# A change to a kernel

A Trainium2 kernel in raw Bass. Each change is traced through the code before it is run; then its result is given, and at the end why.

## The inputs

From the reference program:

~~~python
D_MODEL = 2048
BATCH = 1
SEQ = 256
DEPTH = 2
DEC_BATCH = 8
DEC_SEQ = 8
PAST_LEN = 2048
PAGE_SIZE = 128
N_MIXERS = 2
N_CONV_LAYERS = (DEPTH + 1) // 2
N_MLSTM_LAYERS = DEPTH // 2
CONV_WIDTH = 31
CONV_STATE = CONV_WIDTH - 1
N_HEADS = 8
DV_HEAD = D_MODEL // N_HEADS
DQK_HEAD = DV_HEAD // 2
CHUNK = 64
D_FF = -(-8 * D_MODEL // (3 * 256)) * 256
RMS_EPS = 1e-6
LN_EPS = 1e-5
kernel_name = 'hybrid_conformer_conv_mlstm_decoder_step'
_drawn_inputs = setup_inputs
def setup_inputs(seed: int = 0) -> dict:
    key = jax.random.key(seed)
    ks = iter(jax.random.split(key, 40))
    def nrm(shape, scale):
        return scale * jax.random.normal(next(ks), shape, jnp.float32)
    D = D_MODEL
    NC, NM = N_CONV_LAYERS, N_MLSTM_LAYERS
    HK = N_HEADS * DQK_HEAD
    HV = N_HEADS * DV_HEAD
    return {
        'x_prompt': nrm((BATCH, SEQ, D), 1.0),
        'x_sample': nrm((DEC_BATCH, DEC_SEQ, D), 1.0),
        'cache_conv': nrm((NC, DEC_BATCH, CONV_STATE, D), 0.5),
        'state_C': nrm((NM, DEC_BATCH, N_HEADS, DQK_HEAD, DV_HEAD), 0.3),
        'state_n': nrm((NM, DEC_BATCH, N_HEADS, DQK_HEAD), 0.3),
        'state_m': nrm((NM, DEC_BATCH, N_HEADS), 0.5),
        'conv_w_pw1': nrm((NC, D, 2 * D), D ** -0.5),
        'conv_b_pw1': nrm((NC, 2 * D), 0.02),
        'conv_w_dw': nrm((NC, CONV_WIDTH, D), CONV_WIDTH ** -0.5),
        'conv_b_dw': nrm((NC, D), 0.02),
        'conv_ln_g': 1.0 + nrm((NC, D), 0.05),
        'conv_ln_b': nrm((NC, D), 0.02),
        'conv_w_pw2': nrm((NC, D, D), D ** -0.5),
        'conv_b_pw2': nrm((NC, D), 0.02),
        'mlstm_w_q': nrm((NM, D, HK), D ** -0.5),
        'mlstm_w_k': nrm((NM, D, HK), D ** -0.5),
        'mlstm_w_v': nrm((NM, D, HV), D ** -0.5),
        'mlstm_w_o': nrm((NM, D, HV), D ** -0.5),
        'mlstm_w_i': nrm((NM, D, N_HEADS), D ** -0.5),
        'mlstm_b_i': -3.0 + nrm((NM, N_HEADS), 0.1),
        'mlstm_w_f': nrm((NM, D, N_HEADS), D ** -0.5),
        'mlstm_b_f': 3.0 + nrm((NM, N_HEADS), 0.1),
        'mlstm_g_norm': 1.0 + nrm((NM, HV), 0.05),
        'mlstm_w_out': nrm((NM, HV, D), HV ** -0.5),
        'ffn_w_gate': nrm((DEPTH, D, D_FF), D ** -0.5),
        'ffn_w_up': nrm((DEPTH, D, D_FF), D ** -0.5),
        'ffn_w_down': nrm((DEPTH, D_FF, D), D_FF ** -0.5),
        'norm_mix_pre': 1.0 + nrm((DEPTH, D), 0.05),
        'norm_mix_post': 1.0 + nrm((DEPTH, D), 0.05),
        'norm_ffn_pre': 1.0 + nrm((DEPTH, D), 0.05),
        'norm_ffn_post': 1.0 + nrm((DEPTH, D), 0.05),
    }
def setup_inputs(seed=0):
    import zlib
    import numpy as np
    out = dict(_drawn_inputs(seed))
    spreads = {}
    factors = {}
    for name, (base, spread) in spreads.items():
        noise = np.random.default_rng([zlib.crc32(name.encode()), seed]).standard_normal(out[name].shape)
        drawn = base * np.exp(spread * noise) if base else spread * noise
        out[name] = __import__('jax').numpy.asarray(drawn.astype(out[name].dtype))
    for name, factor in factors.items():
        out[name] = (out[name] * factor).astype(out[name].dtype)
    return out
~~~

## The kernel

This version passes the check below. Parts that the changes do not touch are left out, as marked.

~~~python
from contextlib import ExitStack
import concourse.bass as bass
from concourse import mybir
ALU = mybir.AluOpType
ACT = mybir.ActivationFunctionType
F32 = mybir.dt.float32
F32R = mybir.dt.float32r
P = 128
BIG = -1.0e30
AHEAD = 3
SLOTS = 4
BANKS = 4
class Phase:
    def __init__(self, name, units, groups, dmas):
        self.name, self.units, self.groups, self.dmas = name, units, groups, dmas
# ... lines 16 to 19 left out
    order = [Phase("pw1", C // 2, C // 2, 2), Phase("pw2", C // 2, C // 4, 2), *ups(0),
             Phase("qkv", C // 2, H, 3), Phase("o", C // 2, C // 4, 3), Phase("out", C // 2, C // 4, 2), *ups(1)]
    unit = group = landed = 0
    for p in order:
        p.unit0, p.group0, p.landed0 = unit, group, landed
# ... lines 25 to 41 left out
):
    _, TP, D = x_prompt.shape
    B, L, _ = x_sample.shape
    TS = B * L
    T = TP + TS
    C = D // P
    _, _, H, DK, DV = state_C.shape
    W = conv_w_dw.shape[1]
    TAIL = W - 1
# ... lines 51 to 56 left out
    UNSPLIT = ph["pw1"].units * ph["pw1"].groups
# ... lines 58 to 60 left out
    up_first = {"up0a": 0, "up0b": segs[0] // 2, "up1a": FC // 2, "up1b": FC // 2 + segs[0] // 2}
    seg_of = {"a": 0, "b": segs[0]}
    sq_no = {"pw2": 0, "down0b": 1, "out": 2, "down1b": 3}
    sq_preps = ["pw1", "up0a", "qkv", "up1a"]
    posts = ["up0a", "qkv", "up1a", "end"]
    POST_K = [3, 5, 7, 9]
# ... lines 67 to 72 stand in the diff
            return ctx.enter_context(nc.semaphore(name))
        at = [(nc.sbuf_base + 63) // 64 * 64]
        def sb(name, shape, dt=F32, place=None):
            size = 4
            for n in shape[1:]:
                size *= n
            where = at[0] if place is None else place[0]
            nxt = (where + size + 31) // 32 * 32
            if place is None:
                at[0] = nxt
            else:
                place[0] = nxt
            return nc.alloc_sbuf_tensor_at(name, list(shape), dt, offset=where)
        x = sb("x", [P, C, T])
        xh = sb("xh", [P, C, T], F32R)
        xl_at = at[0]
        xl = sb("xl", [P, C, T], F32R)
        xg = sb("xg", [P, C, T], place=[at[0] - 2 * C * T * 4])
        assert at[0] % 32 == 0 and (C * T * 4) % 32 == 0
# ... lines 92 to 99 stand in the diff
        shared_end = at[0]
        vrows = sb("vrows", [P, 2, P])
        n_wdw = W * C
        vcol = sb("vcol", [P, 2 * P + n_wdw])
        ident = sb("ident", [P, P])
        ones = sb("ones", [P, P])
        eps = sb("eps", [P, 2])
        rx = sb("rx", [P, T])
        rp = sb("rp", [P, T])
        root = sb("root", [P, T])
        sq = sb("sq", [P, 2, 2, T])
        acc = sb("acc", [P, T])
        accA = sb("accA", [P, T])
        accB = sb("accB", [P, T])
        acc2 = sb("acc2", [P, 2, T], place=[at[0] - 2 * T * 4])
        tA = sb("tA", [P, 2, T])
        tB_at = at[0]
        tB = sb("tB", [P, 2, T])
# ... lines 118 to 120 left out
        m0 = sb("m0", [H, B])
        mask_p = sb("mask_p", [P, TP])
        mask_s = sb("mask_s", [TS, TS])
        seg = sb("seg", [TS, B])
        assert at[0] <= nc.sbuf_usable_end, at[0]
        here = [shared_at]
# ... lines 127 to 140 stand in the diff
        WIN, LANES, WSLOTS = TAIL + L, TP // L + B, 3
        u_win = pair("u_win", WSLOTS, WIN * LANES)
        assert spare[0] <= xl_at + C * T * 4
        assert here[0] <= shared_end
        here = [shared_at]
        cell = lambda name, shape: sb(name, shape, place=here)
# ... lines 147 to 170 left out
        here = [shared_at]
# ... lines 172 to 177 left out
        here = [shared_at]
        y_rows = sb("y_rows", [P, 3, D], place=here)
        PS = ctx.enter_context(nc.psum_tensor("PS", [P, 8, 512], F32))
# ... lines 181 to 195 left out
        def vec(name, c, n=1):
            return vcol[:, bass.ds(c + v_at[name], n)]
        raw_in = [sem(f"raw_in{s}") for s in range(SLOTS)]
        hi_done, lo_done, units_used = sem("hi_done"), sem("lo_done"), sem("units_used")
        bank_done = sem("bank_done")
        banks_read = sem("banks_read")
        x_in = [sem("x_in0"), sem("x_in1")]
        vec_in, wdw_in, cache_in, gates_in, C0_in = (sem(n) for n in ("vec_in", "wdw_in", "cache_in", "gates_in", "C0_in"))
        consts_ready, vec_turned, vec_ready = sem("consts_ready"), sem("vec_turned"), sem("vec_ready")
        x_turned, cache_turned, cache_ready = sem("x_turned"), sem("cache_turned"), sem("cache_ready")
        prep_scaled, prep_front, prep_act = sem("prep_scaled"), sem("prep_front"), sem("prep_act")
        prep_sq, prep_hi, prep_lo, prep_sum = sem("prep_sq"), sem("prep_hi"), sem("prep_lo"), sem("prep_sum")
        pair_sum = sem("pair_sum")
        stat_sum, stat_root, stat_inv, ln_step = sem("stat_sum"), sem("stat_root"), sem("stat_inv"), sem("ln_step")
        sums_clear = sem("sums_clear")
        br_out, br_sq, br_acc = sem("br_out"), sem("br_sq"), sem("br_acc")
# ... lines 212 to 217 stand in the diff
        masks_ready, w_if_ready = sem("masks_ready"), sem("w_if_ready")
        head_rows, tables, scores, kv_turned = sem("head_rows"), sem("tables"), sem("scores"), sem("kv_turned")
        decay_in, decay_exp, qw_ready, qn_ready = sem("decay_in"), sem("decay_exp"), sem("qw_ready"), sem("qn_ready")
        kw_ready, kw_seq_ready, v_ready, prob_ready = sem("kw_ready"), sem("kw_seq_ready"), sem("v_ready"), sem("prob_ready")
        den_done, den_abs, den_max, den_inv, num_done = (sem(n) for n in ("den_done", "den_abs", "den_max", "den_inv", "num_done"))
        inter_done, inter_ready = sem("inter_done"), sem("inter_ready")
        hq_ready, hq_sq, hq_sum, hq_ln, hq_rs, hn_ready = (
            sem(n) for n in ("hq_ready", "hq_sq", "hq_sum", "hq_ln", "hq_rs", "hn_ready"))
        Cp_done, Cp_read, Cs_done, C_new, n_scaled, n_done = (
            sem(n) for n in ("Cp_done", "Cp_read", "Cs_done", "C_new", "n_scaled", "n_done"))
        o_gate = sem("o_gate")
        C_out, Cp_out, m_out, n_turned, n_copied, y_turned, y_copied, y_out, stored = (
            sem(n) for n in ("C_out", "Cp_out", "m_out", "n_turned", "n_copied", "y_turned", "y_copied", "y_out", "stored"))
        def landed(phase, k, s):
            return phase.landed0 + 16 * phase.dmas * (k + 1)
        def bank_of(group):
            return (group % 2) * BANKS
        def wait_bank(eng, p, g, m):
            if m < BANKS - 1:
                eng.wait_ge(bank_done, g * 3 + (3 * p.group0 + m + 1))
            else:
# ... lines 239 to 244 stand in the diff
            return g * 3 + sq_no[p.name] * 3 * (C // BANKS)
        def weight_dmas(p, g, j, slot):
            pair = lambda ap: ap.rearrange("(k p) n -> p k n", p=P)
            rows2 = lambda w, first: pair(w)[:, first:first + 2, :]
            half = BANKS // 2 * P
            if p.name == "pw1":
                w = rows2(conv_w_pw1[0], 2 * j)
# ... lines 252 to 261 left out
            else:
                w, first = {"pw2": (conv_w_pw2[0], 0), "o": (mlstm_w_o[0], 0), "out": (mlstm_w_out[0], 0)}.get(
# ... lines 264 to 273 left out
        def _(sp):
            for k in range(2):
                cols = slice(k * D // 2, (k + 1) * D // 2)
                for t in range(2):
                    sp.dma_start(x_rows[:, t, cols], x_prompt[0, t * P:(t + 1) * P, cols]).then_inc(x_in[k], 16)
                sp.dma_start(x_rows2[:, cols], x_sample.rearrange("b t d -> (b t) d")[:, cols]).then_inc(x_in[k], 16)
                if k == 0:
                    sp.wait_ge(vec_in, 16 * len(vec_dmas))
            def load(p, g, j, k_in_phase, n):
                slot = j % SLOTS if p.units % SLOTS == 0 else k_in_phase % SLOTS
                if p is ph["pw1"] or isinstance(n, int) and n < UNSPLIT + SLOTS:
                    if not isinstance(n, int) or n >= SLOTS:
# ... lines 286 to 292 stand in the diff
                first = 0
                if p.name in ("pw1", "pw2"):
# ... lines 295 to 304 stand in the diff
                for t in range(2):
                    sp.dma_start(y_prompt[0, t * P:(t + 1) * P, cols], y_rows[:, t, cols]).then_inc(y_out, 16)
                sp.dma_start(y_sample.rearrange("b t d -> (b t) d")[:, cols], y_rows[0:TS, 2, cols]).then_inc(y_out, 16)
            sp.wait_ge(y_out, 16 * 3 * (C // 4))
        @block.gpsimd
        def _(pool):
            g = nc.gpsimd
            g.memset(ident[:, :], 0.0).then_inc(consts_ready, 1)
# ... lines 313 to 350 left out
            last = g.affine_select(out=seg[:, :], in_=seg[:, :], compare_op=ALU.is_ge, fill=0.0, base=L - 1,
                                   pattern=[[L, B]], channel_multiplier=-1)
            last.then_inc(masks_ready, 1)
            pool.wait_ge(stat_root, 2)
            g.memset(accA[:, :], 0.0).then_inc(conv_sum, 1)
            g.memset(accB[:, :], 0.0).then_inc(conv_sum, 1)
            def conv_sums(c):
                pool.wait_ge(conv_sq, c + 1)
# ... lines 359 to 370 stand in the diff
            g.memset(keep_row[:, :], 1.0)
            g.memset(cut_row[:, :], 0.0).then_inc(masks_ready, 1)
            pool.wait_ge(masks_ready, 4)
            g.memset(keep_row[:, 0:1], 0.0)
            g.memset(keep_row[:, TP:T:L], 0.0)
            g.memset(cut_row[:, 0:1], BIG)
            g.memset(cut_row[:, TP:T:L], BIG).then_inc(masks_ready, 1)
            pool.wait_ge(row_dve, M_STEPS)
            with nc.allow_non_contiguous_dma(reason="64 stabilisers"):
                pool.dma_start(m_prompt.rearrange("l b h -> h (l b)"), m_row[:, TP - 1:TP]).then_inc(m_out, 16)
# ... lines 381 to 401 left out
        def window(p, w, split, before):
            fixed = isinstance(w, int)
            for j in range(p.units):
                for f in before.get(j, []):
                    f()
                k = j + AHEAD
                if p is ph["pw1"] and not (fixed and w * p.units + k >= UNSPLIT):
                    continue
                if fixed:
                    u = w * p.units + k
                    q, r = p, u
                    if u >= p.units * p.groups:
                        if p.name not in follows:
                            continue
                        q, r = follows[p.name], u - p.units * p.groups
                    split(q, r // SLOTS, (q.unit0 + r) % SLOTS, q.unit0 + r)
                else:
                    split(p, w * (p.units // SLOTS) + k // SLOTS, k % SLOTS, w * p.units + (p.unit0 + k))
            for f in before.get(p.units, []):
                f()
        @block.scalar
        def _(act):
            s = nc.scalar
            def split(p, quad, slot, n):
                act.wait_ge(raw_in[slot], landed(p, quad, slot))
                if not isinstance(n, int) or n >= UNSPLIT + SLOTS:
                    act.wait_ge(units_used, n - (SLOTS - 1))
                s.activation(hi[:, slot, :, :], raw[:, slot, :, :], ACT.Copy).then_inc(hi_done, 1)
            def stat(k, *pieces):
                act.wait_ge(stat_sum, k)
                for src, dst in pieces:
                    last = s.activation(dst, src, ACT.Sqrt, bias=eps[:, 0:1], scale=1.0 / D)
                    last.then_inc(stat_root, 1)
            def squares(p, local, group):
                b = bank_of(group)
                for m in range(BANKS):
                    chunk = local * BANKS + m
                    written = br_out if m < BANKS - 1 else banks_read
                    if p.name in ("pw2", "out"):
                        wait_bank(act, p, local, m)
                        if p.name == "pw2":
                            ins = s.activation(branch[:, chunk, :], PS[:, b + m, 0:T], ACT.Identity, bias=vec("b_pw2", chunk))
                        else:
                            ins = s.activation(branch[:, chunk, :], PS[:, b + m, 0:T], ACT.Copy)
# ... lines 446 to 449 left out
            def plain_out(p, local, group):
                wait_bank(act, p, local, BANKS - 1)
                b = bank_of(group)
                s.activation(branch[:, bass.ds(local * BANKS, BANKS), :], PS[:, bass.ds(b, BANKS), 0:T],
                             ACT.Copy).then_inc(banks_read, 1)
            def up_first_half(e):
                act.wait_ge(up_gate, e + 1)
                s.activation(tA[:, :, :], tA[:, :, :], ACT.Silu).then_inc(up_silu, 1)
            def up_second_half(e, chunk):
                act.wait_ge(up_prod, e + 1)
                s.activation(hh[:, bass.ds(chunk, 2), :], tB[:, :, :], ACT.Copy).then_inc(up_hi, 1)
            def glu(local):
                act.wait_ge(glu_in, local + 1)
# ... lines 463 to 479 stand in the diff
                    act.wait_ge(conv_step, conv_done(c))
                    if c >= 2:
                        act.wait_ge(conv_sum, 2 * c)
                    s.activation(sq[:, 0, i, :], branch[:, c, :], ACT.Square).then_inc(conv_sq, 1)
            def prep_square(name, j):
                if name != "pw1":
# ... lines 486 to 492 left out
            def prep(name, j):
                q = C // 2 * prep_no[name] + j
                if name in ("pw1", "up0a", "qkv", "up1a"):
                    layer_norm = {"pw1": "mix_pre0", "up0a": "ffn_pre0", "qkv": "mix_pre1", "up1a": "ffn_pre1"}[name]
                    act.wait_ge(prep_front, q + 1)
                    for c in (2 * j, 2 * j + 1):
                        last = s.activation((xg if name == "pw1" else xh)[:, c, :], x[:, c, :], ACT.Copy,
                                            scale=vec(layer_norm, c))
# ... lines 501 to 518 left out
            def preps(name, then=()):
                out = {j: [lambda j=j: prep(name, j)] for j in range(C // 2)}
                out[C // 2] = list(then)
                return out
# ... lines 523 to 534 left out
            first = ph["pw1"]
            def cache_turn(j):
                act.wait_ge(cache_turned, j + 1)
                for i in range(2):
                    last = s.activation(u_smp[:, 2 * j + i, :, 0:TAIL], PS[:, 4 + j % 4, i * B * TAIL:(i + 1) * B * TAIL].rearrange(
                        "p (b t) -> p b t", b=B), ACT.Copy)
                last.then_inc(cache_ready, 1)
            before = preps("pw1", [lambda: stat_rx(1, 0)])
            for j in range(C // 2):
# ... lines 544 to 575 stand in the diff
            def ffn(l, k_stat, prev):
                a, da, b, db = (ph[f"{n}{l}{s_}"] for s_ in "ab" for n in ("up", "down"))
                before = preps(f"up{l}a")
                bank = BANKS * ((a.group0 - 1) % 2)
                before[0] = [lambda: squares(prev, prev.groups - 1, a.group0 - 1),
                             lambda: stat(k_stat, (PS[:, bank, 0:T], root[:, :]))] + before[0]
                window(a, 0, split, before)
# ... lines 583 to 670 left out
        def _(dve):
            v = nc.vector
            done = [None]
            def split(p, quad, slot, n):
                dve.wait_ge(hi_done, n + (1 - UNSPLIT))
                v.tensor_tensor(lo[:, slot, :, :], raw[:, slot, :, :], hi[:, slot, :, :].bitcast(F32),
                                ALU.subtract).then_inc(lo_done, 1)
                done[0] = n + (1 - UNSPLIT)
            def fence():
                dve.wait_ge(lo_done, done[0])
            def wide(t, n=2):
                return t[:, :].rearrange("p (a t) -> p a t", a=1).broadcast_to([P, n, T])
# ... lines 683 to 695 left out
            def clear_acc():
                fence()
                v.memset(acc[:, :], 0.0).then_inc(br_acc, 1)
            def inverse(k, dst, src=None):
                dve.wait_ge(stat_root, ROOTS[k])
                v.reciprocal(dst[:, :], root[:, :]).then_inc(stat_inv, 1)
                dve.wait_ge(stat_inv, k)
# ... lines 703 to 723 left out
            def glu_out_part(local):
                for i in range(2):
                    c = local * 2 + i
                    dve.wait_ge(glu_sig, local * 2 + (i + 1))
                    v.scalar_tensor_tensor(out=u_prm[:, c, TAIL:TAIL + TP], in0=tA[:, i, 0:TP], scalar=vec("b_pw1", c),
                                           in1=tB[:, i, 0:TP], op0=ALU.add, op1=ALU.mult)
                    last = v.scalar_tensor_tensor(
# ... lines 731 to 734 left out
            def conv_taps(local, taps):
                if taps[0] == 0:
                    dve.wait_ge(u_laid, 2 * local + 2)
                for j in taps:
                    for i in range(2):
                        c = local * 2 + i
                        out, u = branch[:, c, :], u_win[:, c % WSLOTS, j * LANES:j * LANES + T]
                        w_j = vec("w_dw", c + j * C)
                        if j == 0:
                            v.tensor_scalar(out, u, w_j, vec("b_dw", c), ALU.mult, ALU.add).then_inc(conv_step, 1)
                        else:
                            dve.wait_ge(conv_step, local * (2 * W) + (2 * (j - 1) + i + 2))
# ... lines 747 to 752 stand in the diff
                glu_in_part(local, local)
# ... lines 754 to 759 stand in the diff
                if name == "pw1":
                    for c in (2 * j, 2 * j + 1):
                        dve.wait_ge(x_turned, c + 1)
                        last = v.tensor_copy(x[:, c, :], PS[:, 4 + c % 4, 0:T])
                    last.then_inc(prep_front, 1)
                elif name in ("up0a", "qkv", "up1a", "end"):
                    post = {"up0a": "mix_post0", "qkv": "ffn_post0", "up1a": "mix_post1", "end": "ffn_post1"}[name]
                    k = posts.index(name)
                    for n in ((0, 1) if j == 0 else (j + 1,) if j + 1 < C // 2 else ()):
                        pair = slice(2 * n, 2 * n + 2)
                        v.tensor_tensor(branch[:, pair, :], branch[:, pair, :], wide(rp), ALU.mult).then_inc(prep_scaled, 1)
                    dve.wait_ge(prep_scaled, C // 2 * k + j + 1)
                    for c in (2 * j, 2 * j + 1):
                        last = v.scalar_tensor_tensor(out=x[:, c, :], in0=branch[:, c, :], scalar=vec(post, c),
# ... lines 774 to 780 stand in the diff
                    dve.wait_ge(o_gate, j // 2 + 1)
                    v.tensor_tensor(hn[:, two, :], hn[:, two, :], branch[:, two, :], ALU.mult).then_inc(prep_front, 1)
            def pair_add(name, j):
                k = C // 2 * (sq_preps.index(name) - 1) + j
                dve.wait_ge(prep_sq, k + C // 2 + 1)
                if j == 0:
                    v.tensor_copy(acc2[:, :, :], sq[:, 0, :, :]).then_inc(pair_sum, 1)
# ... lines 788 to 790 left out
            def prep_back_part(name, j):
                k = C // 2 * prep_no[name] + j
                dve.wait_ge(prep_hi, k + 1)
                two = slice(2 * j, 2 * j + 2)
                if name in ("pw2", "out"):
                    src = sq[:, j % 2, :, :] if name == "pw2" else hn[:, two, :]
                    v.tensor_tensor(xl[:, two, :], src, xh[:, two, :].bitcast(F32), ALU.subtract).then_inc(prep_lo, 1)
                else:
                    pre = {"pw1": "mix_pre0", "up0a": "ffn_pre0", "qkv": "mix_pre1", "up1a": "ffn_pre1"}[name]
                    for c in (2 * j, 2 * j + 1):
                        last = v.scalar_tensor_tensor(out=xl[:, c, :], in0=x[:, c, :], scalar=vec(pre, c),
                                                      in1=xh[:, c, :].bitcast(F32), op0=ALU.mult, op1=ALU.subtract)
                    last.then_inc(prep_lo, 1)
            def preps(name, first=(), then=()):
                n = C // 2
                out = {j: [lambda j=j: prep_back_part(name, j)] if name != "pw1" else [] for j in range(n)}
                if name != "pw1":
                    for j in range(n):
                        out[max(0, j - 1)].insert(0 if j == 0 else len(out[j - 1]), lambda j=j: prep_front_part(name, j))
                if name == "qkv":
                    for j in range(n):
                        out.setdefault(j + 1, []).append(lambda j=j: pair_add(name, j))
                out[0] = list(first) + out[0]
                out[n] = out.get(n, []) + list(then)
                return out
# ... lines 816 to 821 left out
            first = ph["pw1"]
# ... lines 823 to 825 left out
            dve.wait_ge(vec_ready, 2)
            def zero_past():
                dve.wait_ge(x_turned, C)
                v.memset(u_prm[:, :, 0:TAIL], 0.0).then_inc(conv_step, 1)
            window(first, 0, split, preps("pw1", then=[zero_past, lambda: inverse(1, rx)]))
            p = first
# ... lines 832 to 856 stand in the diff
                with dve.Fori(start, p.groups - 1) as w:
                    done[0] = w * p.units + (p.unit0 + AHEAD - UNSPLIT)
                    window(p, w, split, make(w))
                w = p.groups - 1
                done[0] = w * p.units + (p.unit0 + AHEAD - UNSPLIT)
                window(p, w, split, make(w))
            looped(p, lambda w: squares_window(p, w))
            def ffn(l, k_inv, prev):
# ... lines 865 to 867 left out
                for up, down in ((a, da), (b, db)):
                    e0 = up_first[up.name]
                    def up_window(w):
                        group, e = w + (up.group0 - 1), w + (e0 - 1)
# ... lines 872 to 1044 left out
        def _(pe):
# ... lines 1046 to 1067 left out
            def group(p, g, before=None, single=False, rep=0):
                before = before or {}
                glob = g + p.group0
                rhs = (hh, hl) if p.name[:4] == "down" else (xh, xl)
                b = 0 if single else bank_of(glob)
                if not isinstance(g, int) or glob >= 2:
                    pe.wait_ge(banks_read, glob if single else glob - 1)
                for j in range(p.units):
                    for f in before.get(j, []):
                        f()
                    u = rep * p.units + j
                    n = g * p.units + (p.unit0 + j)
                    unit(p, b, j, u % SLOTS, g * (p.units // SLOTS) + j // SLOTS, n, *rhs)
                for f in before.get(p.units, []):
                    f()
            def phase(p, first=None, single=False):
                start = 0
                if first is not None:
                    group(p, 0, first, single)
                    start = 1
                with pe.Fori(start, p.groups) as g:
                    group(p, g, None, single)
            def sum_over_features(out, src, **kw_):
                return mm(out, ones[:, :], src, skip_group_check=True, **kw_)
# ... lines 1092 to 1113 left out
            def prep_windows(name, then=()):
                out = {j: [lambda j=j: wait_preps(name, j)] for j in range(C // 2)}
                out[C // 2] = list(then)
                return out
# ... lines 1118 to 1132 left out
            for k in range(4):
                n = min(P, n_wdw - k * P)
                ins = turn(PS[:, 1, k * P:k * P + n], wdw_rows[0:n, k, :], ident[0:n, 0:n])
            ins.then_inc(vec_turned, 1)
            def cache_turn(j):
# ... lines 1138 to 1142 left out
                half = B // 2 * TAIL
                for i in range(2):
                    c = 2 * j + i
                    for r in range(2):
                        ins = turn(PS[:, 4 + j % 4, (2 * i + r) * half:(2 * i + r + 1) * half], cache_rows[:, r, c * P:(c + 1) * P],
                                   ident[0:half, 0:half])
                ins.then_inc(cache_turned, 1)
            p = ph["pw1"]
            before = prep_windows("pw1", [lambda: stat_rx("pw1", 0)])
            for j in range(C // 2):
                before[j].append(lambda j=j: cache_turn(j))
            pe.wait_ge(vec_ready, 2)
# ... lines 1155 to 1181 stand in the diff
                group(a, 0, prep_windows(f"up{l}a"))
                group(a, 1, {C // 4 + 1: [lambda: stat_rx(f"up{l}a", a.group0)]})
                with pe.Fori(2, a.groups) as g:
                    group(a, g)
                def wait_h(up, j):
                    pe.wait_ge(h_ready, up_first[up.name] + j + 1)
                group(da, 0, {j: [lambda j=j: wait_h(a, j)] for j in range(da.units)})
# ... lines 1189 to 1197 left out
            def gates(j):
                if j == 0:
                    pe.wait_ge(w_if_ready, 2)
                for c in (2 * j, 2 * j + 1):
                    ins = mm(PS[0:40, 6, 0:T], w_if[:, c, :], x[:, c, :], start=(c == 0), stop=(c == C - 1), skip_group_check=True)
# ... lines 1203 to 1318 left out
    nl, _, tail, _ = inputs["cache_conv"].shape
# ... lines 1320 to 1335 left out
~~~

## The check

Each version is built for the chip and then run in the instruction-level simulator with its race detector on. The run must end, and the outputs must be finite and agree with the reference within bounds. A version can fail by a data race, a semaphore race, a deadlock, NaN or inf, wrong values, a read of memory that it has not written, or a refusal by the build. The simulator fills memory that was never written with NaN and refuses most reads of bytes that still belong to an earlier tile.

## Change 1, to the kernel above

~~~diff
--- before.py
+++ after.py
@@ -67,6 +67,7 @@
     ROOTS = [0, 2, 3, 4, 6, 7, 9, 10, 12, 13]
     LN_VAR = 3
     M_STEPS = 10
+    PE_TAPS = [8, 20]
     ctx = ExitStack()
     with ctx:
         def sem(name):
@@ -92,8 +93,12 @@
         branch_at = [at[0]]
         branch = sb("branch", [P, C, T])
         raw = sb("raw", [P, SLOTS, 2, 512])
+        hi_at = at[0]
         hi = sb("hi", [P, SLOTS, 2, 512], F32R)
+        lo_at = at[0]
         lo = sb("lo", [P, SLOTS, 2, 512], F32R)
+        diags_a = sb("diags_a", [P, 16, P], place=[hi_at + SLOTS * 1024 * 2])
+        diags_b = sb("diags_b", [P, 16, P], place=[lo_at + SLOTS * 1024 * 2])
         shared_at = at[0]
         hh = sb("hh", [P, segs[0], T], F32R)
         hl = sb("hl", [P, segs[0], T], F32R)
@@ -127,14 +132,16 @@
         u_smp = sb("u_smp", [P, C, B, TAIL + L], place=here)
         u_rows_at = here[0]
         cache_rows = sb("cache_rows", [B // 2 * TAIL, 2, D], place=here)
-        u_rows = sb("u_rows", [TS, 2, D], place=[u_rows_at])
+        u_spare = [u_rows_at]
+        u_rows = sb("u_rows", [TS + TAIL, D], place=u_spare)
+        u_new = sb("u_new", [P, C, TS + TAIL], place=u_spare)
+        assert u_spare[0] <= here[0]
         u_prm_at = here[0]
         u_prm = sb("u_prm", [P, C, TAIL + TP], place=here)
         x_rows2 = sb("x_rows2", [TS, D], place=[u_prm_at])
         assert here[0] <= shared_end
         x_rows = sb("x_rows", [P, 2, D], place=[branch_at[0]])
         wdw_rows = sb("wdw_rows", [P, 4, P], place=here)
-        u_new = sb("u_new", [P, C, TS], place=here)
         assert here[0] <= shared_end
         spare = [xl_at]
         pair = lambda name, *shape: sb(name, [P, *shape], place=spare)
@@ -212,6 +219,9 @@
         up_gate, up_silu, up_prod, up_hi, h_ready = (sem(n) for n in ("up_gate", "up_silu", "up_prod", "up_hi", "h_ready"))
         glu_in, glu_sig, u_laid, conv_step, conv_sq, conv_sum = (
             sem(n) for n in ("glu_in", "glu_sig", "u_laid", "conv_step", "conv_sq", "conv_sum"))
+        diag_ready, tail_u, tail_mm, tail_step, tail_out = (
+            sem(n) for n in ("diag_ready", "tail_u", "tail_mm", "tail_step", "tail_out"))
+        mean_sum, mean_sq = sem("mean_sum"), sem("mean_sq")
         u_packed, u_turned, u_copied, u_out = sem("u_packed"), sem("u_turned"), sem("u_copied"), sem("u_out")
         gate_mm, row_dve, row_act, row_turned, row_cols, n0_turned = (
             sem(n) for n in ("gate_mm", "row_dve", "row_act", "row_turned", "row_cols", "n0_turned"))
@@ -239,6 +249,17 @@
                 eng.wait_ge(units_used, g * p.units + (p.unit0 + p.units))
         def conv_done(c):
             return (c // 2) * (2 * W) + (2 * W + c % 2)
+        def diag(d):
+            return (diags_a if d < 16 else diags_b)[:, d % 16, :]
+        def tail_taps(i):
+            first = sum(PE_TAPS[:i])
+            return [(first + n, W - PE_TAPS[i] + n) for n in range(PE_TAPS[i])]
+        def tail_weights(j, slot):
+            quads = raw[:, slot, :, :].rearrange("p k (r n) -> p (k r) n", r=2)
+            w = conv_w_pw1[0].rearrange("(k p) n -> p k n", p=P)[:, 4 * (j % 4):4 * (j % 4) + 4, :]
+            col = (C - 2 + j // 4) * P
+            yield quads[:, :, 0:P], w[:, :, col:col + P]
+            yield quads[:, :, P:2 * P], w[:, :, D + col:D + col + P]
         def acc_count(p, g, m):
             return g * BANKS + (sq_no[p.name] * (C + 1) + 1 + m)
         def out_count(p, g):
@@ -286,7 +307,7 @@
                         sp.wait_ge(units_used, n - (SLOTS - 1))
                 else:
                     sp.wait_ge(lo_done, n - (SLOTS - 1 + UNSPLIT))
-                for dst, src in weight_dmas(p, g, j, slot):
+                for dst, src in (tail_weights(j, slot) if isinstance(g, str) else weight_dmas(p, g, j, slot)):
                     sp.dma_start(dst, src).then_inc(raw_in[slot], 16)
             for p in phases:
                 per = 1 if p.units % SLOTS == 0 else 2
@@ -295,10 +316,13 @@
                     for j in range(p.units):
                         load(p, 0, j, j, p.unit0 + j)
                     first = 1
-                with sp.Fori(first, p.groups // per) as it:
+                with sp.Fori(first, p.groups // per - (p.name == "pw1")) as it:
                     for r in range(per):
                         for j in range(p.units):
                             load(p, it * per + r, j, r * p.units + j, it * (per * p.units) + (p.unit0 + r * p.units + j))
+                if p.name == "pw1":
+                    for j in range(p.units):
+                        load(p, "tail", j, j, UNSPLIT - p.units + j)
             for k in range(C // 4):
                 cols = slice(512 * k, 512 * (k + 1))
                 sp.wait_ge(y_copied, 3 * (k + 1))
@@ -359,12 +383,12 @@
                 pool.wait_ge(conv_sum, 2 * c + 2)
                 g.tensor_tensor(accA[:, :], accA[:, :], branch[:, c, :], ALU.add).then_inc(conv_sum, 1)
                 g.tensor_tensor(accB[:, :], accB[:, :], sq[:, 0, c % 2, :], ALU.add).then_inc(conv_sum, 1)
-            for c in range(C):
+            for c in range(C - 2):
                 conv_sums(c)
-            pool.wait_ge(u_copied, 2 * C // 4)
+            pool.wait_ge(u_copied, C // 4)
             for b in range(B):
-                pool.dma_start(conv_sample[0, b, TAIL - L:TAIL, :], u_rows[b * L:(b + 1) * L, 0, :]).then_inc(u_out, 16)
-            pool.dma_start(conv_prompt[0, 0, :, :], u_rows[0:TAIL, 1, :]).then_inc(u_out, 16)
+                pool.dma_start(conv_sample[0, b, TAIL - L:TAIL, :], u_rows[b * L:(b + 1) * L, :]).then_inc(u_out, 16)
+            pool.dma_start(conv_prompt[0, 0, :, :], u_rows[TS:TS + TAIL, :]).then_inc(u_out, 16)
             pool.wait_ge(prep_front, C // 2 * prep_no["qkv"] + 1)
             pool.dma_start(C0[:, :, :], state_C[0, :, 0, :, :].rearrange("b k v -> k b v")).then_inc(C0_in, 16)
             g.memset(qw_seq[:, :, :], 0.0)
@@ -463,17 +487,29 @@
                 for i in range(2):
                     s.activation(tB[:, i, :], tB[:, i, :], ACT.Sigmoid,
                                  bias=vec("b_pw1", local * 2 + (C + i))).then_inc(glu_sig, 1)
+            def glu_one(i):
+                act.wait_ge(glu_in, C // 2 + i)
+                s.activation(tB[:, i, :], tB[:, i, :], ACT.Sigmoid, bias=vec("b_pw1", 2 * C - 2 + i)).then_inc(glu_sig, 1)
+            def lay_window(c):
+                if c >= WSLOTS:
+                    act.wait_ge(conv_step, conv_done(c - WSLOTS))
+                grid = u_win[:, c % WSLOTS, :].rearrange("p (t l) -> p t l", l=LANES)
+                past = bass.AP(tensor=u_prm, offset=c * (TAIL + TP), ap=[[C * (TAIL + TP), P], [1, WIN], [L, TP // L]])
+                s.activation(grid[:, :, 0:TP // L], past, ACT.Copy)
+                s.activation(grid[:, :, TP // L:LANES], u_smp[:, c, :, :].rearrange("p b t -> p t b"),
+                             ACT.Copy).then_inc(u_laid, 1)
             def lay_windows(local):
                 act.wait_ge(banks_read, local + 1)
                 for i in range(2):
-                    c = local * 2 + i
-                    if c >= WSLOTS:
-                        act.wait_ge(conv_step, conv_done(c - WSLOTS))
-                    grid = u_win[:, c % WSLOTS, :].rearrange("p (t l) -> p t l", l=LANES)
-                    past = bass.AP(tensor=u_prm, offset=c * (TAIL + TP), ap=[[C * (TAIL + TP), P], [1, WIN], [L, TP // L]])
-                    s.activation(grid[:, :, 0:TP // L], past, ACT.Copy)
-                    s.activation(grid[:, :, TP // L:LANES], u_smp[:, c, :, :].rearrange("p b t -> p t b"),
-                                 ACT.Copy).then_inc(u_laid, 1)
+                    lay_window(local * 2 + i)
+            def lay_diags():
+                for i in range(2):
+                    for d, j in tail_taps(i):
+                        s.activation(diag(d), ident[:, :], ACT.Copy, scale=vec("w_dw", C - 2 + i + j * C)).then_inc(diag_ready, 1)
+            def tail_square(i):
+                act.wait_ge(tail_out, i + 1)
+                act.wait_ge(conv_sum, 2 * (C - 2 + i))
+                s.activation(sq[:, 0, i, :], branch[:, C - 2 + i, :], ACT.Square).then_inc(conv_sq, 1)
             def conv_squares(local):
                 for i in range(2):
                     c = local * 2 + i
@@ -544,32 +580,42 @@
                 before[j].append(lambda j=j: cache_turn(j))
             window(first, 0, split, before)
             p = first
-            for w in range(1, p.groups - 1):
+            for w in range(1, p.groups):
                 glu(w - 1)
                 lay_windows(w - 1)
                 if w > 1:
                     conv_squares(w - 2)
-            w = p.groups - 1
-            window(p, w, split, {0: [lambda: glu(w - 1), lambda: lay_windows(w - 1), lambda: conv_squares(w - 2)]})
+                if w == p.groups - 2:
+                    lay_diags()
             p = ph["pw2"]
-            def u_copies():
-                act.wait_ge(banks_read, p.group0)
-                for b in range(B):
-                    last = s.activation(u_new[:, :, b * L:(b + 1) * L], u_smp[:, :, b, TAIL:TAIL + L], ACT.Copy)
-                last.then_inc(u_packed, 1)
-                for half in range(2):
-                    for k in range(C // 4):
-                        act.wait_ge(u_turned, half * (C // 4) + k + 1)
-                        n = TS if half == 0 else TAIL
-                        bank = (k + BANKS * (1 - half) + BANKS * (p.group0 % 2)) % 8
-                        s.activation(u_rows[0:n, half, 512 * k:512 * (k + 1)], PS[0:n, bank, :], ACT.Copy).then_inc(u_copied, 1)
-            def ln_root():
-                act.wait_ge(ln_step, LN_VAR)
-                s.activation(root[:, :], root[:, :], ACT.Sqrt, bias=eps[:, 1:2]).then_inc(stat_root, 1)
+            glu_one(0)
+            act.wait_ge(tail_u, 1)
+            lay_window(C - 2)
+            for j in range(2):
+                split(p, 0, j, p.unit0 + j)
+            conv_squares(first.groups - 2)
+            glu_one(1)
+            act.wait_ge(banks_read, first.groups)
+            lay_window(C - 1)
+            for b in range(B):
+                s.activation(u_new[:, :, b * L:(b + 1) * L], u_smp[:, :, b, TAIL:TAIL + L], ACT.Copy)
+            s.activation(u_new[:, :, TS:TS + TAIL], u_prm[:, :, TP:TP + TAIL], ACT.Copy).then_inc(u_packed, 1)
+            tail_square(0)
+            tail_square(1)
+            act.wait_ge(ln_step, 1)
+            s.activation(tA[:, 1, :], tA[:, 0, :], ACT.Square).then_inc(mean_sq, 1)
+            act.wait_ge(ln_step, LN_VAR)
+            s.activation(root[:, :], root[:, :], ACT.Sqrt, bias=eps[:, 1:2]).then_inc(stat_root, 1)
+            def u_copy(k):
+                act.wait_ge(u_turned, k + 1)
+                s.activation(u_rows[:, 512 * k:512 * (k + 1)], PS[0:TS + TAIL, 4 + k, :], ACT.Copy).then_inc(u_copied, 1)
+            def split_third():
+                act.wait_ge(tail_mm, 2)
+                split(p, 0, 2, p.unit0 + 2)
             before = preps("pw2")
-            before[0] = [lambda: glu(first.groups - 1), lambda: lay_windows(first.groups - 1),
-                         lambda: conv_squares(first.groups - 2), u_copies,
-                         lambda: conv_squares(first.groups - 1), ln_root] + before[0]
+            before[0] = before[0] + [split_third]
+            for k in range(C // 4):
+                before[k + 1] = before[k + 1] + [lambda k=k: u_copy(k)]
             window(p, 0, split, before)
             for w in range(1, p.groups):
                 window(p, w, split, {0: [lambda: squares(p, w - 1, w + (p.group0 - 1))]})
@@ -747,6 +793,55 @@
                             v.scalar_tensor_tensor(out=out, in0=u, scalar=w_j, in1=out, op0=ALU.mult,
                                                    op1=ALU.add).then_inc(conv_step, 1)
             LATE = 5
+            def tail_glu_in(i):
+                dve.wait_ge(units_used, UNSPLIT - 4 * (1 - i))
+                v.tensor_tensor(tA[:, i, :], PS[:, BANKS + 2 * i, 0:T], rx[:, :], ALU.mult)
+                v.tensor_tensor(tB[:, i, :], PS[:, BANKS + 2 * i + 1, 0:T], rx[:, :], ALU.mult).then_inc(glu_in, 1)
+            def tail_glu_out(i):
+                c = C - 2 + i
+                dve.wait_ge(glu_sig, c + 1)
+                v.scalar_tensor_tensor(out=u_prm[:, c, TAIL:TAIL + TP], in0=tA[:, i, 0:TP], scalar=vec("b_pw1", c),
+                                       in1=tB[:, i, 0:TP], op0=ALU.add, op1=ALU.mult)
+                last = v.scalar_tensor_tensor(
+                    out=u_smp[:, c, :, TAIL:TAIL + L], in0=tA[:, i, TP:T].rearrange("p (b t) -> p b t", b=B),
+                    scalar=vec("b_pw1", c), in1=tB[:, i, TP:T].rearrange("p (b t) -> p b t", b=B),
+                    op0=ALU.add, op1=ALU.mult)
+                last.then_inc(banks_read if i else tail_u, 1)
+            def tail_tap(i, j):
+                c = C - 2 + i
+                out, u = branch[:, c, :], u_win[:, c % WSLOTS, j * LANES:j * LANES + T]
+                if j == 0:
+                    dve.wait_ge(u_laid, c + 1)
+                    v.tensor_scalar(out, u, vec("w_dw", c), vec("b_dw", c), ALU.mult, ALU.add).then_inc(tail_step, 1)
+                else:
+                    dve.wait_ge(tail_step, i * (W - PE_TAPS[0]) + j)
+                    v.scalar_tensor_tensor(out=out, in0=u, scalar=vec("w_dw", c + j * C), in1=out, op0=ALU.mult,
+                                           op1=ALU.add).then_inc(tail_step, 1)
+            def tail_join(i):
+                c = C - 2 + i
+                dve.wait_ge(tail_mm, i + 1)
+                dve.wait_ge(tail_step, i * (W - PE_TAPS[0]) + W - PE_TAPS[i])
+                v.tensor_tensor(branch[:, c, :], branch[:, c, :], PS[:, i, 0:T], ALU.add).then_inc(tail_out, 1)
+            def conv_tail():
+                g = C // 2 - 1
+                conv_taps(g - 1, range(0, W - LATE))
+                tail_glu_in(0)
+                conv_taps(g - 1, range(W - LATE, W - LATE + 1))
+                tail_glu_out(0)
+                conv_taps(g - 1, range(W - LATE + 1, W))
+                taps = W - PE_TAPS[0]
+                for j in range(2):
+                    tail_tap(0, j)
+                tail_glu_in(1)
+                for j in range(2, 5):
+                    tail_tap(0, j)
+                tail_glu_out(1)
+                for j in range(5, taps):
+                    tail_tap(0, j)
+                for j in range(W - PE_TAPS[1]):
+                    tail_tap(1, j)
+                tail_join(0)
+                tail_join(1)
             def conv_group(local):
                 if local:
                     conv_taps(local - 1, range(0, W - LATE))
@@ -754,6 +849,9 @@
                 glu_out_part(local)
                 if local:
                     conv_taps(local - 1, range(W - LATE, W))
+            def less_mean(j):
+                two = slice(2 * j, 2 * j + 2)
+                v.tensor_tensor(branch[:, two, :], branch[:, two, :], wide(tA[:, 0, :]), ALU.subtract).then_inc(ln_step, 1)
             def prep_front_part(name, j):
                 q = C // 2 * prep_no[name] + j
                 two = slice(2 * j, 2 * j + 2)
@@ -774,7 +872,8 @@
                                                       in1=x[:, c, :], op0=ALU.mult, op1=ALU.add)
                     last.then_inc(prep_front, 1)
                 elif name == "pw2":
-                    v.tensor_tensor(branch[:, two, :], branch[:, two, :], wide(tA[:, 0, :]), ALU.subtract).then_inc(ln_step, 1)
+                    if j:
+                        less_mean(j)
                     dve.wait_ge(ln_step, LN_VAR + j + 1)
                     v.tensor_tensor(branch[:, two, :], branch[:, two, :], wide(rp), ALU.mult).then_inc(prep_front, 1)
                 elif name == "out":
@@ -832,25 +931,24 @@
             dve.wait_ge(cache_ready, C // 2)
             for w in range(1, p.groups):
                 conv_group(w - 1)
-            w = p.groups - 1
+            conv_tail()
             done[0] = None
-            window(p, w, split, {})
             p = ph["pw2"]
-            def last_conv():
-                g = first.groups - 1
-                conv_group(g)
-                conv_taps(g, range(W))
-            def ln_stats():
-                b = BANKS * ((p.group0 - 1) % 2)
-                dve.wait_ge(stat_sum, 2)
-                v.tensor_scalar(tA[:, 0, :], PS[:, b, 0:T], 1.0 / D, None, ALU.mult).then_inc(ln_step, 1)
-                dve.wait_ge(ln_step, 1)
-                v.tensor_tensor(tA[:, 1, :], tA[:, 0, :], tA[:, 0, :], ALU.mult).then_inc(ln_step, 1)
-                dve.wait_ge(ln_step, 2)
-                v.scalar_tensor_tensor(out=root[:, :], in0=PS[:, b + 1, 0:T], scalar=1.0 / D, in1=tA[:, 1, :],
-                                       op0=ALU.mult, op1=ALU.subtract).then_inc(ln_step, 1)
-                inverse(2, rp)
-            window(p, 0, split, preps("pw2", first=[last_conv, ln_stats], then=[lambda: clear_acc()]))
+            split(p, 0, 0, p.unit0)
+            dve.wait_ge(mean_sum, 1)
+            v.tensor_scalar(tA[:, 0, :], PS[:, 2, 0:T], 1.0 / D, None, ALU.mult).then_inc(ln_step, 1)
+            dve.wait_ge(stat_sum, 2)
+            dve.wait_ge(mean_sq, 1)
+            dve.wait_ge(ln_step, 1)
+            v.scalar_tensor_tensor(out=root[:, :], in0=PS[:, 3, 0:T], scalar=1.0 / D, in1=tA[:, 1, :],
+                                   op0=ALU.mult, op1=ALU.subtract).then_inc(ln_step, LN_VAR - 1)
+            less_mean(0)
+            inverse(2, rp)
+            before = preps("pw2", then=[lambda: clear_acc()])
+            before[0] = [lambda: prep_front_part("pw2", 0), lambda: split(p, 0, 1, p.unit0 + 1),
+                         lambda: prep_front_part("pw2", 1), lambda: prep_back_part("pw2", 0),
+                         lambda: split(p, 0, 2, p.unit0 + 2)]
+            window(p, 0, split, before)
             def squares_window(p, w):
                 return {0: [lambda: add_squares(p, w - 1)]}
             def looped(p, make, start=1):
@@ -1155,27 +1253,53 @@
             group(p, 0, before)
             pe.wait_ge(cache_ready, C // 2)
             group(p, 1)
-            with pe.Fori(2, p.groups) as g:
+            with pe.Fori(2, p.groups - 1) as g:
                 group(p, g)
+            g = p.groups - 1
+            pe.wait_ge(banks_read, g - 1)
+            for j in range(p.units):
+                slot, half = j % SLOTS, j // 4
+                pe.wait_ge(raw_in[slot], landed(p, g * 2 + half, slot))
+                quads = raw[:, slot, :, :].rearrange("p k (r n) -> p (k r) n", r=2)
+                for m in range(2):
+                    for kk in range(4):
+                        k = 4 * (j % 4) + kk
+                        ins = mm(PS[:, BANKS + 2 * half + m, 0:T], quads[:, kk, m * P:(m + 1) * P], xg[:, k, :],
+                                 start=k == 0, stop=k == C - 1, skip_group_check=True)
+                    if j == p.units - 1 and m == 0:
+                        ins.then_inc(bank_done, BANKS - 1)
+                ins.then_inc(units_used, 1)
             p = ph["pw2"]
+            pe.wait_ge(banks_read, p.group0 - 1)
+            pe.wait_ge(diag_ready, sum(PE_TAPS))
+            for i in range(2):
+                c = C - 2 + i
+                pe.wait_ge(u_laid, c + 1)
+                for d, j in tail_taps(i):
+                    ins = mm(PS[:, i, 0:T], diag(d), u_win[:, c % WSLOTS, j * LANES:j * LANES + T],
+                             start=j == W - PE_TAPS[i], stop=j == W - 1, skip_group_check=True)
+                ins.then_inc(tail_mm, 1)
+            pe.wait_ge(conv_sum, 2 * (C - 2) + 2)
+            sum_over_features(PS[:, 2, 0:T], accA[:, :], start=True, stop=False)
+            sum_over_features(PS[:, 3, 0:T], accB[:, :], start=True, stop=False)
+            pe.wait_ge(tail_out, 1)
+            sum_over_features(PS[:, 2, 0:T], branch[:, C - 2, :], start=False, stop=False)
+            pe.wait_ge(conv_sq, C - 1)
+            sum_over_features(PS[:, 3, 0:T], sq[:, 0, 0, :], start=False, stop=False)
+            pe.wait_ge(tail_out, 2)
+            sum_over_features(PS[:, 2, 0:T], branch[:, C - 1, :], start=False, stop=True).then_inc(mean_sum, 1)
+            pe.wait_ge(conv_sq, C)
+            sum_over_features(PS[:, 3, 0:T], sq[:, 0, 1, :], start=False, stop=True).then_inc(stat_sum, 1)
             pe.wait_ge(banks_read, p.group0)
             pe.wait_ge(u_packed, 1)
-            for half in range(2):
-                for k in range(C // 4):
-                    bank = (k + BANKS * (1 - half) + BANKS * (p.group0 % 2)) % 8
-                    for i in range(4):
-                        c = 4 * k + i
-                        if half == 0:
-                            ins = turn(PS[0:TS, bank, i * P:(i + 1) * P], u_new[:, c, :], ident[:, :])
-                        else:
-                            ins = turn(PS[0:TAIL, bank, i * P:(i + 1) * P], u_prm[:, c, TP:TP + TAIL], ident[:, :])
-                    ins.then_inc(u_turned, 1)
-            pe.wait_ge(conv_sum, 2 * C + 2)
-            pe.wait_ge(u_copied, C // 2)
-            b = BANKS * ((p.group0 - 1) % 2)
-            sum_over_features(PS[:, b, 0:T], accA[:, :], start=True, stop=True)
-            sum_over_features(PS[:, b + 1, 0:T], accB[:, :], start=True, stop=True).then_inc(stat_sum, 1)
-            phase(p, prep_windows("pw2"))
+            for k in range(C // 4):
+                for i in range(4):
+                    ins = turn(PS[0:TS + TAIL, 4 + k, i * P:(i + 1) * P], u_new[:, 4 * k + i, :], ident[:, :])
+                ins.then_inc(u_turned, 1)
+            group(p, 0, prep_windows("pw2"))
+            pe.wait_ge(u_copied, C // 4)
+            with pe.Fori(1, p.groups) as g:
+                group(p, g)
             def ffn(l, no):
                 a, da, b_, db = (ph[f"{n}{l}{s_}"] for s_ in "ab" for n in ("up", "down"))
                 stat_post(no, a.group0)
~~~

### Trace

1. Hunks in order.
 - `PE_TAPS = [8, 20]`.
 - `diags_a`, `diags_b` laid over the upper halves of `hi` and `lo`.
 - `u_rows` becomes [94, D]; `u_new` [P, 16, 94] moves behind it, over `cache_rows`.
 - New semaphores `diag_ready`, `tail_u`, `tail_mm`, `tail_step`, `tail_out`, `mean_sum`, `mean_sq`.
 - Helpers `diag`, `tail_taps`, `tail_weights`.
 - SP: pw1's loop is one group shorter, followed by a "tail" group.
 - Pool: sums over 14 chunks, `u_copied` wait 4, new `u_rows` rows.
 - ACT: `glu_one`, `lay_window`, `lay_diags`, `tail_square`, a straight-line tail, `u_copy`, `split_third`.
 - DVE: `conv_tail`, `less_mean`, early splits, reordered pw2 preps.
 - PE: last pw1 group by hand on banks 4-7, taps on banks 0 and 1, sums on banks 2 and 3, packed transposes on banks 4-7.

2. Placement. With C=16, T=320, W=31, LANES=40, `hi` has 4 slots of 4096 bytes. Offset `SLOTS * 1024 * 2` = 8192 is slot 2; 16 diagonals × 512 bytes fill slots 2 and 3 exactly. The other 12 lie in `lo` slots 2 and 3. `u_rows` takes 8192 bytes and `u_new` 16·94·4 = 6016, together 14208, under the 16384 of `cache_rows`. ACT passed every `cache_turned` wait before writing `u_new`, so the PE reads of `cache_rows` are over. Any other reader is in omitted lines.

3. SP tail loads. The loop covers groups 1..6, then n = 56..63, slots 0..3 twice, waiting for `units_used` n-3 = 53..60. Each unit issues two DMAs, so a slot reaches 16·2·16 = 512, which is pw2's `landed0`. PE waits `landed(p, 14 or 15, slot)` = 480 or 512. Unit j carries row chunks 4(j%4)..+3 and columns of chunk 14 + j//4 plus their D-shifted partners; the PE index `k = 4 * (j % 4) + kk` matches. The counts agree.

4. PE tail on banks 4-7. `pe.wait_ge(banks_read, g - 1)` is 6, meaning group 5's banks were read. Units 0..3 write banks 4,5; units 4..7 write 6,7. DVE waits `units_used` 60, then 64. `bank_done` gains 3 once, giving 24, the base pw2 expects. Can a wait see the middle of that increment? Remaining waits are at most 21 for pw1 and at least 25 for pw2, so no. DVE reads 4,5 while PE writes 6,7, separate banks.

5. GLU counts. `glu_in` is 7 after local 6, then 8 and 9; `glu_one(i)` waits 8+i. `glu_sig` goes 14 → 15 → 16; `tail_glu_out` waits c+1 = 15, 16. Its last instruction raises `tail_u`, then `banks_read` to 8. ACT waits on both before windows 14 and 15.

6. Windows. Chunk 14 uses slot 2 after `conv_done(11)` = 373; chunk 15 uses slot 0 after `conv_done(12)` = 434. Total `conv_step` is 1 + 62·7 = 435, so both are met. Chunk 13 is in slot 1, untouched. Does anything overwrite `u_win` while PE reads it? It shares `xl`, first written by DVE `prep_back_part("pw2", 0)`, after `tail_join` waited `tail_mm` 2.

7. Taps. i=0: PE 23..30, DVE 0..22. i=1: PE 11..30, DVE 0..10. Diagonals 0..7 and 8..27, 28 in all, equal to the `diag_ready` wait. Starts are j=23 and 11, stops j=30. Each DVE tap waits for its predecessor; joins wait 23 and 34. Weight data in `vcol` was already read by DVE behind `vec_ready` 2, and ACT has since waited on DVE. A diagonal is its own transpose, so `lhsT.T @ rhs` scales each partition.

8. Bank use 0-3. PE waits `banks_read` 7, so group 6 is read. Banks 0 and 1 hold taps, 2 and 3 hold sums. The two open sums are in different banks, hence different zero regions by the Trainium skill page "PSUM — Partial Sum Buffer". DVE reads bank 0 with PE at bank 1 or beyond. pw2 group 0 rewrites 0-3 only after its first prep, which DVE finishes after reading all four.

9. Sums. Pool reaches `conv_sum` 2 + 28 = 30, the PE wait. `tail_square(0)` needs 28 (chunk 12 summed), `tail_square(1)` needs 30. `conv_sq` ends at 16, with PE waiting 15 and 16. Chunks 14 and 15 are added by matmul from `branch` and `sq`, so each feature is counted once.

10. Statistics. `ln_step`: 1 after the mean, 3 after the variance, 4 after `less_mean(0)`; front(0) waits 4, and front(j) adds one and waits 4+j. ACT squares `tA[:, 0, :]` into `tA[:, 1, :]` after `ln_step` 1; DVE's last read of that half preceded `banks_read` 8. The DVE combination waits `mean_sq` and takes one PSUM input. `stat_root` becomes 3 = `ROOTS[2]`. `less_mean(0)` alters `branch` after `stat_sum` 2, when PE, Pool and ACT are finished with it.

11. Splits against diagonals. Units 64 and 65 touch slots 0 and 1 only. Unit 66 on ACT follows `tail_mm` 2; DVE follows `hi_done` 3; unit 67 comes in the window after both. `hi_done` order is 1,2,3,4 on ACT, with DVE asking for the same values. `lo_done` 1 frees raw slot 0 for unit 68. This closes the new overlay.

12. Deadlock run. ACT: glu_one(0), `tail_u`, window 14, two splits (raw freed by PE alone), squares 12 and 13, glu_one(1). DVE meanwhile needs `glu_sig` 15, `u_laid` 15 and `glu_sig` 16, each produced in that chain, and `units_used` 64, which PE raises. ACT then needs `tail_out`, for which DVE needs `tail_mm`, for which PE needs `u_laid` 16, already issued. No cycle appears.

13. State output. PE waits `banks_read` 8 and `u_packed`, transposes 94 columns into banks 4-7; ACT copies each to `u_rows`; Pool waits 4 and stores rows 0..63 and 64..93. PE waits `u_copied` 4 before group 1 reuses banks 4-7. DMA count is still nine. `xh` over `xg` is written after `units_used` 64.

14. Increments larger than one on compute (`LN_VAR - 1`, `BANKS - 1`): the Trainium skill overview lists compute semaphores as incrementing by 1. No printed line of the passing kernel does otherwise, so a small doubt about a builder restriction stays.

15. Weighing: no certain fault was found. The riskiest access is the diagonals inside `hi`/`lo` slots 2 and 3, closed by `act.wait_ge(tail_mm, 2)` in `split_third`. Residual doubt lies with the multi-step increments and omitted waiters. The forecast is a pass.

Verdict before the run: it passes the check (chance of passing: 82 in 100).

### Result

The version passed the check. It also gave the right result on a Trainium2 chip.

## Why change 1 passed

A near version failed with a data race:

~~~text
PsumBankConflict: PSUM bank conflict (core 0): Activation READ(PS) and the earlier DVE READ(PS) both use PSUM bank 2, partitions 0-31, and nothing orders them: the earlier instruction is DVE instruction #542 and engine Activation is only synchronized with DVE instructions through #540.
Prior Instruction I-5657 : DVE TensorScalarPtr wait:S[mean_sum]>=1 out=[dt.float32@tA_74_set:[[640, 128], [1, 320]]] in=[dt.float32@PS_set+1024:[[4096, 128], [1, 320]], 0.00048828125] op0=AluOpType.mult reverse0=False op1=AluOpType.bypass reverse1=False apply_transpose=False is_tensor_scalar_addr=False is_scalar_tensor_tensor=False is_tensor_tensor_scan=False negate_second_output=False  update:S[ln_step]++1
[cut]
~~~

From that version to this one:

~~~diff
--- before.py
+++ after.py
@@ -603,6 +603,6 @@
             tail_square(0)
             tail_square(1)
-            act.wait_ge(mean_sum, 1)
-            s.activation(tA[:, 1, :], PS[:, 2, 0:T], ACT.Square, scale=1.0 / D).then_inc(mean_sq, 1)
+            act.wait_ge(ln_step, 1)
+            s.activation(tA[:, 1, :], tA[:, 0, :], ACT.Square).then_inc(mean_sq, 1)
             act.wait_ge(ln_step, LN_VAR)
             s.activation(root[:, :], root[:, :], ACT.Sqrt, bias=eps[:, 1:2]).then_inc(stat_root, 1)
~~~

The easiest place to break was bank 2, which holds the feature sum for the mean. PE finishes it with `.then_inc(mean_sum, 1)`, and DVE then reads it in `v.tensor_scalar(tA[:, 0, :], PS[:, 2, 0:T], 1.0 / D, None, ALU.mult)`.

In the near version ACT also waited for `mean_sum` 1 and read `PS[:, 2, 0:T]` for its Square. One increment released both readers and nothing ordered them. The message names that pair: an Activation read and the earlier DVE read #542, bank 2, with ACT synchronized only through #540.

Here ACT reads `tA[:, 0, :]` in SBUF instead, behind `act.wait_ge(ln_step, 1)`. DVE raises `ln_step` on the instruction that writes those values, so this wait orders the data and ACT no longer touches bank 2. DVE waits for `mean_sq` 1 before it reads `tA[:, 1, :]`, and only afterwards adds `LN_VAR - 1` to `ln_step`. The exchange therefore has no cycle.

The deciding rule is in the message: unordered uses of one bank, in the same 32-partition quadrant, by two engines are refused, two reads included. The PSUM skill page agrees and says that read against read collides on the chip too. The near version on a chip: not run.

The trace in hindsight. Step 10 came nearest to the deciding place: it found that ACT squares `tA[:, 0, :]` after `ln_step` 1 and that the DVE combination waits for `mean_sq`. It checked those buffers and counts but never asked whether ACT and DVE could read bank 2 together. Step 8 compared DVE only with PE on the low banks, and step 15 ranked another access as riskiest. The pass was thus reached without testing the near version's fault.

The result settles step 14's doubt: the increments `BANKS - 1` = 3 and `LN_VAR - 1` = 2 are accepted by the build, and the version ran correctly on the chip. Step 2 left other readers of `cache_rows` to omitted lines; no fault showed there.

To carry over. When a change lets two engines consume one PSUM result, check that their reads of that bank are ordered with each other, not only with the PE write; a shared wait on the producer's semaphore does not do that.
